# A change to a kernel

A Trainium2 kernel in Tile for eight cores. Each change is traced through the code before it is run; then its result is given, and at the end why.

## The inputs

From the reference program:

~~~python
D_MODEL = 1024
BATCH = 1
SEQ = 1024
DEPTH = 1
MEM_LEN = 256
DIFF_HEADS = 8
DIFF_HEAD_DIM = 64
DIFF_V_DIM = 2 * DIFF_HEAD_DIM
DIFF_QK_WIDTH = DIFF_HEADS * 2 * DIFF_HEAD_DIM
DIFF_WIDTH = DIFF_HEADS * DIFF_V_DIM
CONV_WIDTH = D_MODEL
CONV_K = 3
MEM_HEADS = 4
MEM_HEAD_DIM = 256
MEM_WIDTH = MEM_HEADS * MEM_HEAD_DIM
N_BRANCH = 3
D_FF = 4 * D_MODEL
Q_BLOCK = 128
NORM_EPS = 1e-6
MASK_VALUE = -1e30
SPLIT_SIZES = (DIFF_QK_WIDTH, DIFF_QK_WIDTH, DIFF_WIDTH, 3 * CONV_WIDTH, MEM_WIDTH, N_BRANCH * D_MODEL)
SPLIT_POINTS = tuple(int(v) for v in np.cumsum(SPLIT_SIZES)[:-1])
PROJ_WIDTH = int(sum(SPLIT_SIZES))
kernel_name = "hybrid_diffattn_shortconv_memxattn_block"
_drawn_inputs = setup_float32
def setup_float32(seed: int = 0) -> dict:
    key = jax.random.key(0)
    ks = jax.random.split(key, 26)
    f32 = jnp.float32
    L = DEPTH
    def nrm(k, shape, scale):
        return jax.random.normal(k, shape, f32) * scale
    def gain(k, shape):
        return 1.0 + 0.05 * jax.random.normal(k, shape, f32)
    return {
        'x': nrm(ks[0], (BATCH, SEQ, D_MODEL), 1.0),
        'mem': nrm(ks[1], (BATCH, MEM_LEN, D_MODEL), 1.0),
        'norm_mix_g': gain(ks[2], (L, D_MODEL)),
        'norm_mem_g': gain(ks[3], (L, D_MODEL)),
        'w_in': nrm(ks[4], (L, D_MODEL, PROJ_WIDTH), D_MODEL ** -0.5),
        'b_gate': nrm(ks[5], (L, N_BRANCH * D_MODEL), 0.1),
        'q_norm_g': gain(ks[6], (L, DIFF_HEAD_DIM)),
        'k_norm_g': gain(ks[7], (L, DIFF_HEAD_DIM)),
        'lam_q1': nrm(ks[8], (L, DIFF_HEAD_DIM), 0.1),
        'lam_k1': nrm(ks[9], (L, DIFF_HEAD_DIM), 0.1),
        'lam_q2': nrm(ks[10], (L, DIFF_HEAD_DIM), 0.1),
        'lam_k2': nrm(ks[11], (L, DIFF_HEAD_DIM), 0.1),
        'subln_g': gain(ks[12], (L, DIFF_V_DIM)),
        'w_attn_o': nrm(ks[13], (L, DIFF_WIDTH, D_MODEL), DIFF_WIDTH ** -0.5),
        'conv_w': nrm(ks[14], (L, CONV_K, CONV_WIDTH), CONV_K ** -0.5),
        'w_conv_o': nrm(ks[15], (L, CONV_WIDTH, D_MODEL), CONV_WIDTH ** -0.5),
        'w_mem_kv': nrm(ks[16], (L, D_MODEL, 2 * MEM_WIDTH), D_MODEL ** -0.5),
        'mq_norm_g': gain(ks[17], (L, MEM_HEAD_DIM)),
        'mk_norm_g': gain(ks[18], (L, MEM_HEAD_DIM)),
        'w_mem_o': nrm(ks[19], (L, MEM_WIDTH, D_MODEL), MEM_WIDTH ** -0.5),
        'w_o': nrm(ks[20], (L, D_MODEL, D_MODEL), D_MODEL ** -0.5),
        'norm_mlp_g': gain(ks[21], (L, D_MODEL)),
        'w_mlp_in': nrm(ks[22], (L, D_MODEL, D_FF), D_MODEL ** -0.5),
        'w_mlp_out': nrm(ks[23], (L, D_FF, D_MODEL), D_FF ** -0.5),
    }
def setup_float32(seed=0):
    import zlib
    import numpy as np
    out = dict(_drawn_inputs(seed))
    spreads = {}
    factors = {'norm_mem_g': 8.0,
     'k_norm_g': 2.818,
     'lam_k1': 24.24,
     'lam_q2': 8.0,
     'subln_g': 12.867,
     'mq_norm_g': 8.0,
     'mk_norm_g': 8.0,
     'norm_mlp_g': 3.69}
    for name, (base, spread) in spreads.items():
        noise = np.random.default_rng([zlib.crc32(name.encode()), seed]).standard_normal(out[name].shape)
        drawn = base * np.exp(spread * noise) if base else spread * noise
        out[name] = __import__('jax').numpy.asarray(drawn.astype(out[name].dtype))
    for name, factor in factors.items():
        out[name] = (out[name] * factor).astype(out[name].dtype)
    return out
def setup_inputs():
    return {k: jnp.asarray(v).astype(jnp.bfloat16) for k, v in setup_float32(0).items()}
~~~

## The kernel

This version passes the check below.

~~~python
from concourse import bass, mybir
import concourse.tile as tile
AF = mybir.ActivationFunctionType
ALU = mybir.AluOpType
X = mybir.AxisListType.X
BF = mybir.dt.bfloat16
F32 = mybir.dt.float32
HF = mybir.dt.float16
ALL = ("core_a", "core_b", "hbm")
EPS = 1e-6
def input_shard_spec():
    return {
        "x": (None, ALL, None),
        "conv_w": (None, None, ALL),
        "mem": (None, "hbm", None),
    }
def kernel(tc: tile.TileContext, ins: dict, outs: list) -> None:
    nc = tc.nc
    out = outs[0]
    pe, act, dve, pool, sp = nc.tensor, nc.scalar, nc.vector, nc.gpsimd, nc.sync
    pid_s = sp.partition_id()
    pid_p = pool.partition_id()
    from contextlib import ExitStack
    with ExitStack() as es:
        cst = es.enter_context(tc.sbuf_pool(name="cst", bufs=1))
        wbp = es.enter_context(tc.sbuf_pool(name="wbp", bufs=11))
        wrk = es.enter_context(tc.sbuf_pool(name="wrk", bufs=2))
        psS = es.enter_context(tc.psum_pool(name="psS", bufs=2))
        psM = es.enter_context(tc.psum_pool(name="psM", bufs=2))
        psT = es.enter_context(tc.psum_pool(name="psT", bufs=1))
        psO = es.enter_context(tc.psum_pool(name="psO", bufs=1))
        ET = mybir.EngineType
        hT = [cst.tile([128, 2, 8, 2, 128], HF, name=f"hT{i}") for i in range(2)]
        kvA = cst.tile([128, 8, 512], HF, name="G")
        cm = cst.tile([128, 2, 8, 128], HF, name="cm")
        cvA, mmA = cm[:, 0], cm[:, 1]
        atA = cst.tile([128, 8, 128], HF, name="atA")
        gzA = cst.tile([128, 8, 3, 128], HF, name="gzA")
        ces = es.enter_context(ExitStack())
        cc = ces.enter_context(
            tc.collective(
                replica_groups=[list(range(8))],
                shared_outs=[t[:] for t in (*hT, kvA, cm, atA, gzA)],
                sems=9,
            )
        )
        def gather(dst, src, sem, wait=True):
            inc = cc.remote_dma_broadcast_einops(dst, src, remote_sem=sem, repeat="R p f -> S p R f")
            if wait:
                cc.wait_inc(sem, inc, acquire=[dst])
            return lambda: cc.wait_inc(sem, inc, acquire=[dst])
        def a2a(dst, src, sem):
            inc = cc.remote_dma_broadcast_einops(dst, src, remote_sem=sem, rearrange="R P S F -> S P R F")
            cc.wait_inc(sem, inc, acquire=[dst])
        def dep(a, b, why):
            tc.add_manual_dep(a.ins, b.ins.name, mybir.DependencyInfo(mybir.DependencyClass.Sync, mybir.DependencyReason.DATA), reason=why)
        xo = cst.tile([128, 1024], BF, name="xo")
        memx = wbp.tile([128, 1024], BF, name="wb")
        sp.dma_start(out=xo[:], in_=ins["x"][0])
        sp.dma_start(out=memx[:], in_=ins["mem"][0])
        act.preload_act_table_set("natural_log_exp_and_others")
        prA = cst.tile([16, 128], BF, name="prA")
        act.dma_start(out=prA[0:8, :], in_=ins["norm_mix_g"][0].rearrange("(j p) -> j p", p=128))
        act.dma_start(out=prA[8:16, :], in_=ins["norm_mem_g"][0].rearrange("(j p) -> j p", p=128))
        NPR = 23
        prB = cst.tile([NPR, 128], BF, name="prB")
        head = pid_s // 2
        win = ins["w_in"][0].rearrange("(k p) c -> p k c", p=128)
        wkv = ins["w_mem_kv"][0].rearrange("(k p) c -> p k c", p=128)
        w4 = [wbp.tile([128, 4096], BF, name="wb")]
        wm = wbp.tile([128, 2, 8, 256], BF, name="wb")
        wmk, wmv = wm[:, 0], wm[:, 1]
        w4 += [wbp.tile([128, 4096], BF, name="wb") for _ in range(2)]
        wt = {}
        def load_in(n, off, wd, ti, o, col):
            wt[n] = w4[ti][:, o * 1024:(o + wd) * 1024].rearrange("p (k c) -> p k c", k=8)
            return sp.dma_start(out=wt[n], in_=win[:, :, bass.ds(col + off, 128 * wd)])
        c1, c2, c3 = pid_s * 128, head * 256, pid_s * 384
        sp.dma_start(out=wmk, in_=wkv[:, :, bass.ds(head * 256, 256)])
        load_in("k", 1024, 1, 0, 0, c1)
        sp.dma_start(out=prB[17:19, :], in_=ins["mq_norm_g"][0].rearrange("(j p) -> j p", p=128))
        sp.dma_start(out=prB[19:21, :], in_=ins["mk_norm_g"][0].rearrange("(j p) -> j p", p=128))
        for r, n in ((14, "q_norm_g"), (15, "k_norm_g")):
            sp.dma_start(out=prB[r:r + 1, :].rearrange("o (c d) -> o c d", c=2), in_=ins[n][0:1, None, :].to_broadcast([1, 2, 64]))
        sp.dma_start(out=prB[0:3, :], in_=ins["b_gate"][0, bass.ds(c3, 384)].rearrange("(b c) -> b c", b=3))
        early = [load_in("q", 0, 1, 0, 1, c1), load_in("v", 2048, 1, 0, 2, c1)]
        early.append(sp.dma_start(out=wmv, in_=wkv[:, :, bass.ds(head * 256 + 1024, 256)]))
        early += [load_in("xc", 3072, 1, 1, 0, c1), load_in("gc", 5120, 1, 1, 1, c1), load_in("qm", 6144, 2, 1, 2, c2)]
        early += [load_in("g", 7168, 3, 2, 0, c3), load_in("gb", 4096, 1, 2, 3, c1)]
        big = {}
        chain = list(early)
        todo = []
        for n in ("w_mem_o", "w_conv_o", "w_attn_o", "w_o"):
            for i in range(2):
                todo.append(((n, i), ins[n][0].rearrange("(k p) c -> p k c", p=128)[:, i * 4:i * 4 + 4]))
        for i in range(8):
            todo.append((("w1", i), ins["w_mlp_in"][0].rearrange("(k p) c -> p k c", p=128)[:, :, i * 512:i * 512 + 512]))
        for i in range(8):
            todo.append((("w2", i // 4, i % 4), ins["w_mlp_out"][0].rearrange("(k p) c -> p k c", p=128)[:, i % 4 * 8:i % 4 * 8 + 8, i // 4 * 512:i // 4 * 512 + 512]))
        def load_big(*tags, after=None):
            for tag in tags:
                key, src = todo.pop(0)
                t = cst.tile([128, 4096], BF, name=tag) if tag else wbp.tile([128, 4096], BF, name="wb")
                d = sp.dma_start(out=t[:], in_=src)
                dep(d, chain[-2], "few loads in flight")
                if after:
                    dep(d, after, "exchanges first")
                chain.append(d)
                big[key] = t
        onef = cst.tile([128, 128], F32, name="onef")
        dve.memset(onef[:], 1.0)
        ident = cst.tile([128, 128], BF, name="ident")
        pool.affine_select(out=ident[:], in_=onef[:], compare_op=ALU.is_equal, fill=0.0, base=0, pattern=[[-1, 128]], channel_multiplier=1)
        idh = cst.tile([128, 128], HF, name="idh")
        pool.affine_select(out=idh[:], in_=onef[:], compare_op=ALU.is_equal, fill=0.0, base=0, pattern=[[-1, 128]], channel_multiplier=1)
        for r, c, n in ((21, 0, "lam_q1"), (21, 1, "lam_q2"), (22, 0, "lam_k1"), (22, 1, "lam_k2")):
            pool.dma_start(out=prB[r:r + 1, c * 64:c * 64 + 64], in_=ins[n][0:1, :])
        pool.dma_start(out=prB[16:17, :], in_=ins["subln_g"][0].rearrange("(j p) -> j p", p=128))
        pool.dma_start(out=prB[11:14, :], in_=ins["conv_w"][0])
        pool.dma_start(out=prB[3:11, :], in_=ins["norm_mlp_g"][0].rearrange("(j p) -> j p", p=128))
        mask = cst.tile([128, 128], BF, name="mask")
        dve.memset(mask[:], 0.0)
        pool.affine_select(out=mask[:], in_=mask[:], compare_op=ALU.is_ge, fill=-1e30, base=0, pattern=[[-1, 128]], channel_multiplier=1)
        o256 = cst.tile([128, 128], BF, name="o256")
        dve.memset(o256[:], 1.0 / 256)
        obd = cst.tile([128, 128], BF, name="obd")
        dve.memset(obd[:], 0.0)
        dve.memset(obd[0:64, 0:64], 1.0 / 64)
        dve.memset(obd[64:128, 64:128], 1.0 / 64)
        o128 = cst.tile([128, 128], BF, name="o128")
        dve.memset(o128[:], 1.0 / 128)
        epst = cst.tile([128, 1], F32, name="epst")
        dve.memset(epst[:], EPS)
        B4 = cst.tile([128, 4, 1024], HF, name="B")
        q0, q1, kn = B4[:, 0], B4[:, 1], B4[:, 2]
        v = B4[:, 3].rearrange("p (a b) -> p a b", a=8)
        dve.memset(q0[64:128, :], 0.0)
        dve.memset(q1[0:64, :], 0.0)
        def rsqrt(dst, src, scale=1.0, bias=None):
            act.activation(out=dst, in_=src, func=AF.Ln, scale=scale, bias=epst[:] if bias is None else bias)
            act.activation(out=dst, in_=dst, func=AF.Exp, scale=-0.5)
        ms = ces.enter_context(ExitStack())
        ms.enter_context(tc.manual_schedule(engines={ET.PE, ET.Activation, ET.DVE, ET.Pool}))
        EF = [cst.tile([128, 4, 1024], HF, name=n) for n in "EF"]
        junk = EF[0][:, 0]
        ss = cst.tile([128, 4], F32, name="ss")
        rs = cst.tile([128, 4], F32, name="rs")
        dg = cst.tile([128, 3, 128], HF, name="dg")
        gA = cst.tile([128, 16], F32, name="gA")
        A4 = cst.tile([128, 4, 1024], HF, name="A")
        memT = A4[:, 0].rearrange("p (b c) -> p b c", b=8)
        qmT, sqm = A4[:, 2].rearrange("p (a b) -> p a b", a=2), A4[:, 3].bitcast(BF).rearrange("p (a b) -> p a b", a=2)
        pw = psM.tile([128, 128], F32, name="pm")
        def warm(n):
            for i in range(n):
                pe.matmul(pw[:], lhsT=o256[:], rhs=o256[:], start=True, stop=True)
        warm(24)
        dve.scalar_tensor_tensor(EF[0][:, 1, 0:512], xo[:, 0:512], 1.0, xo[:, 0:512], ALU.mult, ALU.mult, accum_out=ss[:, 0:1])
        act.activation(out=junk[:, 0:512], in_=xo[:, 512:1024], func=AF.Square, accum_out=ss[:, 1:2])
        dve.tensor_scalar(ss[:, 2:3], ss[:, 0:1], 1.0 / 1024, EPS, ALU.mult, ALU.add)
        rsqrt(rs[:, 0:1], ss[:, 1:2], 1.0 / 1024, ss[:, 2:3])
        pt = psM.tile([128, 16], BF, name="pm")
        pe.transpose(pt[:], prA[:], ident[0:16, 0:16])
        dve.tensor_copy(gA[:], pt[:])
        xT = cst.tile([128, 8, 128], BF, name="xT")
        px = psO.tile([128, 8, 128], BF, name="po")
        for k in range(8):
            pe.transpose(px[:, k], xo[:, k * 128:k * 128 + 128], ident[:])
        dve.tensor_scalar(dg[:, 0], ident[:], rs[:, 0:1], None, ALU.mult)
        hTo = cst.tile([128, 8, 128], HF, name="hTo")
        hp = []
        for hf in range(2):
            pt = (psM, psT)[hf].tile([128, 4, 128], F32, name=("pm", "pt")[hf])
            hp.append(pt)
            for j in range(4):
                k = hf * 4 + j
                pe.matmul(pt[:, j], lhsT=xo[:, k * 128:(k + 1) * 128], rhs=dg[:, 0], start=True, stop=True)
        warm(4)
        def own(c):
            h = dve.tensor_tensor(hTo[:, c * 2:c * 2 + 2], hp[c // 2][:, c % 2 * 2:c % 2 * 2 + 2], gA[:, c * 2:c * 2 + 2, None].to_broadcast([128, 2, 128]), ALU.mult)
            waits.append(gather(hT[c // 2][:, c % 2].rearrange("p R k r -> p R (k r)"), hTo[:, c * 2:c * 2 + 2].rearrange("p k r -> p (k r)"), cc.sems[(0, 1, 6, 7)[c]], False))
            return h
        waits = []
        act.activation(out=junk, in_=memx[:], func=AF.Square, accum_out=ss[:, 3:4])
        rsqrt(rs[:, 1:2], ss[:, 3:4], 1.0 / 1024)
        holds = [own(0), own(1)]
        dve.tensor_scalar(dg[:, 1], ident[:], rs[:, 1:2], None, ALU.mult)
        mp = [psS.tile([128, 4, 128], F32, name="S") for _ in range(2)]
        for k in range(8):
            pe.matmul(mp[k // 4][:, k % 4], lhsT=memx[:, k * 128:(k + 1) * 128], rhs=dg[:, 1], start=True, stop=True)
        warm(6)
        holds += [own(2), own(3)]
        for w in waits:
            w()
        dve.tensor_tensor(memT[:, 0:4], mp[0][:], gA[:, 8:12, None].to_broadcast([128, 4, 128]), ALU.mult)
        for k in range(4, 8):
            act.mul(memT[:, k], mp[1][:, k - 4], gA[:, 8 + k:9 + k])
        holds.append(dve.tensor_copy(xT[:], px[:]))
        for i, d in enumerate(early):
            dep(d, holds[0] if i == 0 else holds[4] if i < 3 else early[i - 3], "gather first")
        def hrows(k, h0, nR):
            return hT[k // 4][:, k // 2 % 2, h0:h0 + nR, k % 2, :]
        kvS = cst.tile([128, 512], HF, name="mmS")
        sq = wrk.tile([128, 2, 128], BF, name="sqk")
        pk = psM.tile([128, 2, 128], F32, name="pm")
        for d in range(2):
            for i, k in enumerate((0, 1, 2, 3, 4, 5, 6, 7)):
                pe.matmul(pk[:, d], lhsT=wmk[:, k, d * 128:d * 128 + 128], rhs=memT[:, k], start=i == 0, stop=i == 7)
        act.activation(out=sq[:], in_=pk[:], func=AF.Square)
        warm(8)
        pK = psS.tile([128, 2, 512], F32, name="S")
        pQ = psS.tile([128, 2, 512], F32, name="S")
        def qk(c, ns):
            for p, n in ns:
                for h in range(2):
                    for k in (c * 2, c * 2 + 1):
                        pe.matmul(p[:, h], lhsT=wt[n][:, k], rhs=hrows(k, 4 * h, 4), start=k == 0, stop=k == 7)
        qk(0, ((pK, "k"),))
        qk(1, ((pK, "k"),))
        gB = cst.tile([128, NPR], F32, name="gB")
        pt = psT.tile([128, NPR], BF, name="pt")
        pe.transpose(pt[:], prB[:], ident[0:NPR, 0:NPR])
        dve.tensor_copy(gB[:], pt[:])
        sm = cst.tile([128, 16], F32, name="sm")
        dve.scalar_tensor_tensor(sm[:, 0:1], gB[:, 14:15], 0.125, gB[:, 15:16], ALU.mult, ALU.mult)
        dve.scalar_tensor_tensor(sm[:, 1:3], gB[:, 17:19], 1.0 / 16, gB[:, 19:21], ALU.mult, ALU.mult)
        dve.tensor_scalar(sm[:, 3:4], gB[:, 16:17], 0.8, None, ALU.mult)
        lp = cst.tile([128, 2], F32, name="lp")
        dve.memset(lp[:], 0.0)
        dve.tensor_tensor(lp[0:64, 0:1], gB[0:64, 21:22], gB[0:64, 22:23], ALU.mult)
        dve.tensor_tensor(lp[64:128, 1:2], gB[64:128, 21:22], gB[64:128, 22:23], ALU.mult)
        pn = psM.tile([128, 128], F32, name="pm")
        for d in range(2):
            pe.matmul(pn[:], lhsT=o256[:], rhs=sq[:, d], start=d == 0, stop=d == 1)
        rk = wrk.tile([128, 128], F32, name="rk")
        rsqrt(rk[:], pn[:])
        for d in range(2):
            dve.scalar_tensor_tensor(kvS[:, d * 128:d * 128 + 128], pk[:, d], sm[:, 1 + d:2 + d], rk[:], ALU.mult, ALU.mult)
        ms.close()
        ms.enter_context(tc.manual_schedule(engines={ET.PE}))
        def proj(p, lhs, h, ks=range(8)):
            for k in ks:
                pe.matmul(p, lhsT=lhs[:, k], rhs=hrows(k, 4 * h, 4), start=k == 0, stop=k == 7)
        for c in range(2):
            qk(c, ((pQ, "q"),))
        for c in range(2, 4):
            qk(c, ((pK, "k"), (pQ, "q")))
        def squares(p, sk):
            for h in range(2):
                act.activation(out=sk[h], in_=p[:, h], func=AF.Square)
            return sk
        def vproj(h, p):
            for t in range(4):
                for k in range(8):
                    pe.matmul(p[:, t], lhsT=hrows(k, h * 4 + t, 1).rearrange("p a r -> p (a r)"), rhs=wt["v"][:, k], start=k == 0, stop=k == 7)
            dve.tensor_copy(v[:, h * 4:h * 4 + 4], p[:])
        def inv(ps, sqs):
            rr = []
            for p, x in zip(ps, sqs):
                pe.matmul(p[:], lhsT=obd[:], rhs=x, start=True, stop=True)
            for p in ps:
                r = wrk.tile([128, 512], F32, name="rk")
                rr.append(r)
                act.activation(out=r[:], in_=p[:], func=AF.Ln, bias=epst[:])
            for r in rr:
                act.activation(out=r[:], in_=r[:], func=AF.Exp, scale=-0.5)
            return rr
        def qnorm(g, r):
            cs = slice(g * 512, g * 512 + 512)
            dve.tensor_tensor(q0[0:64, cs], pQ[0:64, g], r[0:64, :], ALU.mult)
            dve.tensor_tensor(q1[64:128, cs], pQ[64:128, g], r[64:128, :], ALU.mult)
        sk, sqq = squares(pK, [wrk.tile([128, 512], BF, name="sqk")[:] for _ in range(2)]), squares(pQ, [EF[1][:, h].bitcast(BF)[:, 0:512] for h in range(2)])
        pl = psM.tile([128, 2], F32, name="pm")
        pe.matmul(pl[:], lhsT=onef[:], rhs=lp[:], start=True, stop=True)
        act.activation(out=sm[:, 4:6], in_=pl[:], func=AF.Exp)
        dve.scalar_tensor_tensor(sm[:, 6:7], sm[:, 5:6], -0.2, sm[:, 4:5], ALU.add, ALU.subtract)
        nlam = sm[:, 6:7]
        pv = psT.tile([128, 256], F32, name="pt")
        for k in range(8):
            pe.matmul(pv[:], lhsT=memT[:, k], rhs=wmv[:, k], start=k == 0, stop=k == 7)
        dve.tensor_copy(kvS[:, 256:512], pv[:])
        gather(kvA[:], kvS[:], cc.sems[8])
        rr = inv([psM.tile([128, 512], F32, name="pm") for _ in range(2)], sk)
        for h in range(2):
            dve.scalar_tensor_tensor(kn[:, h * 512:h * 512 + 512], pK[:, h], sm[:, 0:1], rr[h][:], ALU.mult, ALU.mult)
        vproj(0, psO.tile([128, 4, 128], F32, name="po"))
        (r,) = inv([psT.tile([128, 512], F32, name="pt")], [sqq[1]])
        qnorm(1, r)
        vproj(1, psM.tile([128, 4, 128], F32, name="pm"))
        (r,) = inv([psM.tile([128, 512], F32, name="pm")], [sqq[0]])
        qnorm(0, r)
        pX = psO.tile([128, 512], F32, name="po")
        proj(pX[:], wt["xc"], 0)
        xsv = {0: wrk.tile([128, 512], HF, name="xs")}
        act.copy(xsv[0][:], pX[:])
        ms.close()
        load_big(*[None] * 9)
        hTq = cst.tile([128, 8, 8, 64], HF, name="hTq")
        par = pid_p % 2
        for k in range(8):
            pool.tensor_copy(hTq[:, k], hT[k // 4][:, k // 2 % 2, :, k % 2, bass.ds(par * 64, 64)])
        kmT = cst.tile([128, 2, 256], HF, name="kmT")
        vm = cst.tile([128, 2, 256], HF, name="vm")
        pair = kvA[:, bass.ds(pid_p // 2 * 2, 2)]
        pool.tensor_copy(kmT.rearrange("p d (a m) -> p a d m", a=2), pair[:, :, 0:256].rearrange("p a (d m) -> p a d m", d=2))
        vmc = pool.tensor_copy(vm[:], pair[:, :, 256:512])
        icv = cst.tile([128, 2050], HF, name="icv")
        inner, cv = icv[:, 0:1026], icv[:, 1026:2050]
        dve.memset(inner[:, 0:2], 0.0)
        G4 = cst.tile([128, 4096], HF, name="G")
        gzS = G4[:, 0:3072].rearrange("p (s b r) -> p s b r", s=8, b=3)
        pTm = G4[:, 3072:4096].rearrange("p (m q) -> p m q", m=2)
        cvS = cst.tile([128, 8, 128], HF, name="cvS")
        mmS = cst.tile([128, 8, 2, 64], HF, name="mmS")
        rqm = cst.tile([128, 4], F32, name="rqm")
        def f_xc(h):
            p = psM.tile([128, 512], F32, name="pm")
            proj(p[:], wt["xc"], h)
            xsv[h] = wrk.tile([128, 512], HF, name="xs")
            act.copy(xsv[h][:], p[:])
        def f_gc(h):
            p = psM.tile([128, 512], F32, name="pm")
            proj(p[:], wt["gc"], h)
            dve.tensor_tensor(inner[:, 2 + h * 512:514 + h * 512], p[:], xsv[h][:], ALU.mult)
            if h:
                tap = cst.tile([128, 2, 1024], F32, name="tap")
                dep(pool.tensor_scalar(tap[:, 0], inner[:, 0:1024], gB[:, 11:12], None, ALU.mult), vmc, "memory first")
                pool.tensor_scalar(tap[:, 1], inner[:, 1:1025], gB[:, 12:13], None, ALU.mult)
                pool.tensor_tensor(tap[:, 0], tap[:, 0], tap[:, 1], ALU.add)
                pool.tensor_scalar(tap[:, 1], inner[:, 2:1026], gB[:, 13:14], None, ALU.mult)
                pool.tensor_tensor(cv, tap[:, 0], tap[:, 1], ALU.add)
        def f_gb(h):
            p = psM.tile([128, 4, 128], F32, name="pm")
            proj(p.rearrange("p a b -> p (a b)"), wt["gb"], h)
            dve.tensor_tensor(cvS[:, h * 4:h * 4 + 4], p[:], cv[:, h * 512:h * 512 + 512].rearrange("p (a b) -> p a b", a=4), ALU.mult)
            if h:
                a2a(cvA, cvS[:], cc.sems[2])
        def f_g(br, h):
            p = psM.tile([128, 4, 128], F32, name="pm")
            proj(p.rearrange("p a b -> p (a b)"), wt["g"][:, :, br * 128:br * 128 + 128], h)
            act.activation(out=gzS[:, h * 4:h * 4 + 4, br], in_=p[:], func=AF.Identity, bias=gB[:, br:br + 1])
            if br == 2 and h:
                a2a(gzA.rearrange("p s b r -> p s (b r)"), gzS.rearrange("p s b r -> p s (b r)"), cc.sems[5])
        def f_qm(d):
            p = psM.tile([128, 512], F32, name="pm")
            for k in range(8):
                pe.matmul(p[:], lhsT=wt["qm"][:, k, d * 128:d * 128 + 128], rhs=hTq[:, k].rearrange("p a b -> p (a b)"), start=k == 0, stop=k == 7)
            act.activation(out=sqm[:, d], in_=p[:], func=AF.Square)
            dve.tensor_copy(qmT[:, d], p[:])
            if d:
                load_big(None, "hTq")
        pms = {}
        def f_mS(t2):
            if t2 == 0:
                pr = psM.tile([128, 4], F32, name="pm")
                for t in range(4):
                    for d in range(2):
                        pe.matmul(pr[:, t:t + 1], lhsT=sqm[:, d, t * 128:t * 128 + 128], rhs=o256[:, 0:1], start=d == 0, stop=d == 1)
                rsqrt(rqm[:], pr[:])
            S = psM.tile([128, 2, 256], F32, name="pm")
            nm = wrk.tile([128, 2], F32, name="nmm")
            ls = wrk.tile([128, 2], F32, name="lsm")
            for u in range(2):
                t = t2 * 2 + u
                for d in range(2):
                    pe.matmul(S[:, u], lhsT=qmT[:, d, t * 128:t * 128 + 128], rhs=kmT[:, d], start=d == 0, stop=d == 1)
            dve.tensor_reduce(nm[:], S[:], X, ALU.max, negate=True)
            dve.tensor_tensor(nm[:], nm[:], rqm[:, t2 * 2:t2 * 2 + 2], ALU.mult)
            pm = wrk.tile([128, 2, 256], HF, name="pmm")
            for u in range(2):
                t = t2 * 2 + u
                act.activation(out=pm[:, u], in_=S[:, u], func=AF.Exp, scale=rqm[:, t:t + 1], bias=nm[:, u:u + 1], accum_out=ls[:, u:u + 1])
            pms[t2] = pm, ls
        def f_mT(t2):
            pm, ls = pms[t2]
            dve.reciprocal(ls[:], ls[:])
            ptm = psT.tile([128, 2, 2, 128], HF, name="pt")
            for u in range(2):
                dve.tensor_scalar(pm[:, u], pm[:, u], ls[:, u:u + 1], None, ALU.mult)
                for m in range(2):
                    pe.transpose(ptm[:, m, u], pm[:, u, m * 128:m * 128 + 128], idh[:])
            act.copy(pTm[:, :, t2 * 256:t2 * 256 + 256], ptm.rearrange("p m u q -> p m (u q)"))
        def f_mO():
            for e in range(2):
                p = psM.tile([128, 512], F32, name="pm")
                for m in range(2):
                    pe.matmul(p[:], lhsT=vm[:, m, e * 128:e * 128 + 128], rhs=pTm[:, m], start=m == 0, stop=m == 1)
                act.copy(mmS[:, :, e, :], p.rearrange("p (s r) -> p s r", r=64))
            a2a(mmA, mmS.rearrange("p s e r -> p s (e r)"), cc.sems[3])
            load_big("tap", "A")
        F = [(f_gc, 0), (f_xc, 1), (f_gc, 1), (f_qm, 0), (f_qm, 1), (f_g, 0, 0), (f_mS, 0), (f_g, 0, 1), (f_mS, 1), (f_g, 1, 0),
             (f_mT, 0), (f_g, 1, 1), (f_mT, 1), (f_gb, 0), (f_mO,), (f_gb, 1), (f_g, 2, 0), (f_g, 2, 1)]
        plan = {7: (1, 1), 6: (1, 1), 5: (1, 1), 4: (1, 2), 3: (1, 1), 2: (1, 1), 1: (1, 2), 0: (1, 1)}
        assert sum(a + b for a, b in plan.values()) == len(F)
        def fill(n):
            for _ in range(n):
                f, *a = F.pop(0)
                f(*a)
        atS = cst.tile([128, 8, 128], HF, name="atS")
        pos = {}
        def scores(t):
            n = (t + 1) * 128
            m = n - 128
            w = EF[t % 2]
            nm = wrk.tile([128, 2], F32, name="nm")
            ls = wrk.tile([128, 2], F32, name="ls")
            if t < 4:
                S2 = psS.tile([128, 2, 512], F32, name="S")
            for c, qt in enumerate((q0, q1)):
                S = S2[:, c] if t < 4 else psS.tile([128, 1024], F32, name="S")
                lh = qt[:, t * 128:t * 128 + 128]
                for c0 in range(0, m, 512):
                    e = min(m, c0 + 512)
                    pe.matmul(S[:, c0:e], lhsT=lh, rhs=kn[:, c0:e], start=True, stop=True)
                pe.matmul(S[:, m:n], lhsT=lh, rhs=kn[:, m:n], start=True, stop=False)
                pe.matmul(S[:, m:n], lhsT=ident[:], rhs=mask[:], start=False, stop=True)
                if t >= 4:
                    dve.tensor_reduce(nm[:, c:c + 1], S[:, 0:n], X, ALU.max, negate=True)
                    act.activation(out=w[:, c, 0:n], in_=S[:, 0:n], func=AF.Exp, bias=nm[:, c:c + 1], accum_out=ls[:, c:c + 1])
            if t < 4:
                dve.tensor_reduce(nm[:], S2[:, :, 0:n], X, ALU.max, negate=True)
                for c in range(2):
                    act.activation(out=w[:, c, 0:n], in_=S2[:, c, 0:n], func=AF.Exp, bias=nm[:, c:c + 1], accum_out=ls[:, c:c + 1])
            return ls
        def combine(t, ls):
            n = (t + 1) * 128
            w = EF[t % 2]
            dve.reciprocal(ls[:], ls[:])
            dve.tensor_scalar(w[:, 0, 0:n], w[:, 0, 0:n], ls[:, 0:1], None, ALU.mult)
            dve.tensor_scalar(w[:, 1, 0:n], w[:, 1, 0:n], ls[:, 1:2], nlam, ALU.mult, ALU.mult)
            dve.tensor_tensor(w[:, 2, 0:n], w[:, 0, 0:n], w[:, 1, 0:n], ALU.add)
        def flip(t):
            w = EF[t % 2]
            pt = psT.tile([128, 8, 128], HF, name="pt")
            for b in range(t + 1):
                pe.transpose(pt[:, b], w[:, 2, b * 128:b * 128 + 128], idh[:])
            aT = w[:, 3].rearrange("p (a b) -> p a b", a=8)
            if t % 2 == 0:
                act.copy(aT[:, 0:t + 1], pt[:, 0:t + 1])
            else:
                dve.tensor_copy(aT[:, 0:t + 1], pt[:, 0:t + 1])
        def av(t):
            aT = EF[t % 2][:, 3].rearrange("p (a b) -> p a b", a=8)
            if t % 4 == 3:
                pos[t // 4] = psO.tile([128, 4, 128], F32, name="po")
            po = pos[t // 4]
            for b in range(t + 1):
                pe.matmul(po[:, t % 4], lhsT=v[:, b], rhs=aT[:, b], start=b == 0, stop=b == t)
        def subln_sq(o):
            so = wrk.tile([128, 512], BF, name="sqk")
            act.activation(out=so[:], in_=o, func=AF.Square)
            return so
        def subln(t, o, so):
            p2 = psM.tile([128, 512], F32, name="pm")
            pe.matmul(p2[:], lhsT=o128[:], rhs=so[:], start=True, stop=True)
            r = wrk.tile([128, 512], F32, name="rk")
            rsqrt(r[:], p2[:])
            return dve.scalar_tensor_tensor(atS[:, t:t + 4].rearrange("p a b -> p (a b)"), o, sm[:, 3:4], r[:], ALU.mult, ALU.mult)
        mmv = mmA.rearrange("p (h b) (e r) -> p h e b r", b=2, e=2)
        def oproj(p, n, src, js):
            for i, j in enumerate(js):
                for k in range(8):
                    w = big[n, k // 4].rearrange("p (k c) -> p k c", k=4)
                    pe.matmul(p[:, i], lhsT=w[:, k % 4, j * 128:j * 128 + 128], rhs=src(k), start=k == 0, stop=k == 7)
        mem_src, conv_src, attn_src = (lambda k: mmv[:, k // 2, k % 2]), (lambda k: cvA[:, k]), (lambda k: atA[:, k])
        for t in range(7, -1, -1):
            ls = scores(t)
            fill(plan[t][0])
            if t < 7:
                flip(t + 1)
            fill(plan[t][1])
            if t < 7:
                av(t + 1)
            if t == 3:
                o4 = hTo[:, 0:4].rearrange("p a b -> p (a b)")
                dve.tensor_copy(o4, pos[1].rearrange("p a b -> p (a b)"))
            combine(t, ls)
        ms.enter_context(tc.manual_schedule(engines={ET.PE}))
        so = subln_sq(o4)
        flip(0)
        subln(4, o4, so)
        pMm = psS.tile([128, 8, 128], F32, name="S")
        pCv = psS.tile([128, 8, 128], F32, name="S")
        oproj(pMm[:, 0:1], "w_mem_o", mem_src, range(0, 1))
        av(0)
        o0 = pos[0].rearrange("p a b -> p (a b)")
        so = subln_sq(o0)
        oproj(pMm[:, 1:4], "w_mem_o", mem_src, range(1, 4))
        last_at = subln(0, o0, so)
        oproj(pMm[:, 4:8], "w_mem_o", mem_src, range(4, 8))
        ms.close()
        a2a(atA[:], atS[:], cc.sems[4])
        load_big(None, None, "hT0", "hT1", "B", "E", "F", after=last_at)
        gate = gzA.rearrange("p s b r -> p (s b) r").rearrange("p (b k) r -> p b k r", b=3)
        for br in (2, 1, 0):
            act.activation(out=gate[:, br], in_=gate[:, br], func=AF.Sigmoid)
        oproj(pCv, "w_conv_o", conv_src, range(8))
        xgT = cst.tile([128, 8, 128], BF, name="hTo")
        gm = gB[:, 3:11]
        dve.tensor_tensor(xgT[:], xT[:], gm[:, :, None].to_broadcast([128, 8, 128]), ALU.mult)
        load_big(None, None)
        mg = cst.tile([128, 8, 128], BF, name="mg")
        dve.tensor_tensor(mg[:], pMm[:], gate[:, 2], ALU.mult)
        tmp = cst.tile([128, 8, 128], BF, name="mmS")
        dve.tensor_tensor(tmp[:], pCv[:], gate[:, 1], ALU.mult)
        dve.tensor_tensor(mg[:], mg[:], tmp[:], ALU.add)
        banks = [(psM, "pm"), (psM, "pm"), (psO, "po"), (psT, "pt")]
        for g in range(4):
            p = banks[g][0].tile([128, 2, 128], F32, name=banks[g][1])
            oproj(p, "w_attn_o", attn_src, (g * 2, g * 2 + 1))
            tmp = wrk.tile([128, 2, 128], BF, name="xs")
            dve.tensor_tensor(tmp[:], p[:], gate[:, 0, g * 2:g * 2 + 2], ALU.mult)
            dve.tensor_tensor(mg[:, g * 2:g * 2 + 2], mg[:, g * 2:g * 2 + 2], tmp[:], ALU.add)
        load_big(None, None)
        x2, x2g, sx, x2r = (cst.tile([128, 8, 128], BF, name=n) for n in ("cvS", "atS", "mmS", "icv"))
        for g in range(4):
            p = banks[g][0].tile([128, 2, 128], F32, name=banks[g][1])
            oproj(p, "w_o", lambda k: mg[:, k], (g * 2, g * 2 + 1))
            for u in range(2):
                j = g * 2 + u
                dve.scalar_tensor_tensor(x2g[:, j], p[:, u], gm[:, j:j + 1], xgT[:, j], ALU.mult, ALU.add)
            dve.tensor_tensor(x2[:, g * 2:g * 2 + 2], p[:], xT[:, g * 2:g * 2 + 2], ALU.add)
        hid = cst.tile([128, 32, 128], BF, name="G")
        for i in range(8):
            w = big["w1", i].rearrange("p (k c) -> p k c", k=8)
            p = psM.tile([128, 4, 128], F32, name="pm")
            for j in range(4):
                for k in range(8):
                    pe.matmul(p[:, j], lhsT=w[:, k, j * 128:j * 128 + 128], rhs=x2g[:, k], start=k == 0, stop=k == 7)
            rl = wrk.tile([128, 4, 128], BF, name="xs")
            act.activation(out=rl[:], in_=p[:], func=AF.Relu)
            dve.tensor_tensor(hid[:, i * 4:i * 4 + 4], rl[:], rl[:], ALU.mult)
            if i == 1:
                act.activation(out=sx[:], in_=x2[:], func=AF.Square)
                pt = psT.tile([128, 8, 128], BF, name="pt")
                for k in range(8):
                    pe.transpose(pt[:, k], x2[:, k], ident[:])
                act.copy(x2r[:], pt[:])
            if i == 2:
                pq = psO.tile([128, 1], F32, name="po")
                for k in range(8):
                    pe.matmul(pq[:], lhsT=sx[:, k], rhs=o256[:, 0:1], start=k == 0, stop=k == 7)
                r2 = cst.tile([128, 1], F32, name="r2")
                dve.tensor_scalar(r2[:], pq[:], 0.25, EPS, ALU.mult, ALU.add)
                dve.reciprocal(r2[:], r2[:])
        x2f = x2r.rearrange("p k c -> p (k c)")
        assert not todo
        oX, oY = cst.tile([128, 2, 8, 256], BF, name="hTq"), cst.tile([128, 2, 8, 256], BF, name="tap")
        outA = [oX[:, 0], oX[:, 1], oY[:, 1, :, 0:128], oY[:, 0], oY[:, 1, :, 128:256]]
        ces.close()
        cc = es.enter_context(
            tc.collective(replica_groups=[list(range(8))], shared_outs=[oX[:], oY[:]], sems=5, stream="fin"))
        orow = cst.tile([128, 1024], BF, name="mg")
        ov = out[0].rearrange("(r p) c -> p r c", p=128)
        for i, (c0, c1) in enumerate(((0, 256), (256, 512), (512, 640), (640, 896), (896, 1024))):
            nh = c0 // 512
            p = psM.tile([128, 512], F32, name="pm")
            for k in range(32):
                w = big["w2", nh, k // 8].rearrange("p (k c) -> p k c", k=8)
                pe.matmul(p[:, 0:c1 - c0], lhsT=hid[:, k], rhs=w[:, k % 8, c0 - nh * 512:c1 - nh * 512], start=k == 0, stop=k == 31)
            dve.scalar_tensor_tensor(orow[:, c0:c1], p[:, 0:c1 - c0], r2[:], x2f[:, c0:c1], ALU.mult, ALU.add)
            gather(outA[i], orow[:, c0:c1], cc.sems[i])
            sp.dma_start(out=ov[:, :, c0:c1], in_=outA[i])
~~~

## The check

Each version is built for the chip and then run in the instruction-level simulator with its race detector on. The run must end, and the outputs must be finite and agree with the reference within bounds. A version can fail by a data race, a semaphore race, a deadlock, NaN or inf, wrong values, a read of memory that it has not written, or a refusal by the build. The simulator fills memory that was never written with NaN and refuses most reads of bytes that still belong to an earlier tile. Tile gives a tile its slot at its first write; tiles of one tag take their slots in the order in which the code first writes them, while other ready work may be reordered; a deadlock over slots is found when the kernel is built.

## Change 1, to the kernel above

~~~diff
--- before.py
+++ after.py
@@ -1,5 +1,7 @@
 from concourse import bass, mybir
 import concourse.tile as tile
+from concourse.libnrt import PhysicalAddress
+from concourse.replica_groups import get_dma_mask_from_physical, logical_to_physical_core_id
 AF = mybir.ActivationFunctionType
 ALU = mybir.AluOpType
 X = mybir.AxisListType.X
@@ -559,5 +561,15 @@
                 w = big["w2", nh, k // 8].rearrange("p (k c) -> p k c", k=8)
                 pe.matmul(p[:, 0:c1 - c0], lhsT=hid[:, k], rhs=w[:, k % 8, c0 - nh * 512:c1 - nh * 512], start=k == 0, stop=k == 31)
             dve.scalar_tensor_tensor(orow[:, c0:c1], p[:, 0:c1 - c0], r2[:], x2f[:, c0:c1], ALU.mult, ALU.add)
-            gather(outA[i], orow[:, c0:c1], cc.sems[i])
+            if i < 4:
+                gather(outA[i], orow[:, c0:c1], cc.sems[i])
+            else:
+                for arm in tc.SwitchCoreId([ET.Pool]):
+                    me = arm.logical % 8
+                    phys = [logical_to_physical_core_id(arm.logical - me + r, arm.node_id_4) for r in range(8)]
+                    masks = [get_dma_mask_from_physical(q, phys[0]) for q in phys]
+                    dst = PhysicalAddress.from_phys(phys[0], node_id=arm.node_id_4)
+                    cc.remote_dma(outA[i][:, me], orow[:, c0:c1], remote_sem=cc.sems[i], pid=dst.pnc, routing_id=dst.rid, dma_engine_mask=masks[me])
+                    if me == 0:
+                        cc.wait_inc(cc.sems[i], sum(bin(q).count("1") for q in masks), acquire=[outA[i]])
             sp.dma_start(out=ov[:, :, c0:c1], in_=outA[i])
~~~

### Trace

1. The diff, hunk by hunk.
 - Hunk 1 adds two imports: `PhysicalAddress`, and `get_dma_mask_from_physical` with `logical_to_physical_core_id`. No buffer is touched.
 - Hunk 2 keeps `gather(outA[i], orow[:, c0:c1], cc.sems[i])` for i = 0 to 3.
 - Hunk 2 also replaces the i = 4 gather by a Pool switch over core ids. Each arm calls `cc.remote_dma` from `orow[:, 896:1024]` into `outA[4][:, me]`, addressed to `phys[0]`, with `cc.sems[4]`. Only the `me == 0` arm calls `cc.wait_inc(..., acquire=[outA[i]])`.
 - The store `sp.dma_start(out=ov[:, :, c0:c1], in_=outA[i])` is unchanged and stays outside the switch. No pool tag, PSUM bank or tile size changes.

2. Shapes of the new transfer.
 `outA` is `[oX[:, 0], oX[:, 1], oY[:, 1, :, 0:128], oY[:, 0], oY[:, 1, :, 128:256]]`. Entry 4 therefore has shape [128, 8, 128], and `[:, me]` gives [128, 128].
 The source `orow[:, 896:1024]` is [128, 128] in BF, as is `oY`. The destination partitions come from dim 0 and each run is 128 elements, or 256 bytes. Shapes and types agree, with no cast.
 The row index is also right. The view `"(r p) c -> p r c"` puts row block r at position r, and core r computes its own 128 rows, so `me` selects the correct block on the receiver.

3. Do the addresses name the intended receiver?
 With eight cores `me = arm.logical % 8`, so `arm.logical - me` is 0 and `phys` lists ranks 0 to 7. `dst` is built from `phys[0]` in every arm.
 For me = 0 the copy goes to the core itself, for me = 3 to block 3 on core 0, and for me = 7 to block 7 on core 0. All eight blocks of core 0's `outA[4]` are covered, and no two senders share a block.
 No arm has a destination other than `phys[0]`.

4. Can core 0's wait pass early, or never?
 The wait amount is `sum(bin(q).count("1") for q in masks)`, one count per set engine bit of each sender's mask. Each sender passes `dma_engine_mask=masks[me]`, so the eight senders' masks are exactly the eight summed.
 If each participating engine posts one increment, the full sum means that all eight blocks have landed. The Trainium skill's page on DMA says that only the full count shows that all the data is there.
 How `remote_dma` counts a masked transfer is in the builder and is not printed. On the printed arithmetic the count matches, and `cc.sems[4]` has no other user in the collective of `sems=5`. Nothing here points to a wrong count.

5. Is the source ready and kept?
 `dve.scalar_tensor_tensor(orow[:, c0:c1], ...)` writes columns 896 to 1023 before the switch, and Tile records `orow` as an input of the remote copy. No later line writes `orow`. That closes the sender side on all eight cores.

6. Who writes `outA[4]` on cores 1 to 7 before the store reads it?
 In the version before, `gather` used a broadcast: `cc.remote_dma_broadcast_einops(dst, src, ..., repeat="R p f -> S p R f")`. Every core received all eight blocks and then waited on the semaphore.
 After the change, by step 3, every destination is core 0. On core 3, say, nothing sends into `oY[:, 1, :, 128:256]`.
 The earlier gathers do not cover these bytes. i = 2 fills `oY[:, 1, :, 0:128]`, i = 3 fills `oY[:, 0]`, and i = 0 and 1 fill `oX`. Of the 8192 bytes of `oY` per partition, the missing ones are eight runs of 256 bytes, or 2048 bytes. The first run begins at element 2048 + 128 = 2176.

7. Does the store run on those cores?
 `sp.dma_start(out=ov[:, :, c0:c1], in_=outA[i])` is indented in the `for i` loop, after the `if/else`, and is not inside `if me == 0`. Every core executes it for i = 4 and reads all of `outA[4]`.
 On core 3 that reads the 2048 bytes per partition that no copy wrote under this tile.

8. What lies in those bytes?
 `oY` has the tag `tap` in pool `cst`, where `bufs=1`. Its slot first held `tap`, F32 of [2, 1024], 8192 bytes. `load_big("tap", "A")` then put a BF tile of 4096 elements there, also 8192 bytes.
 The `todo` order gives the content. The first nine loads end with `("w1", 0)`, the pair in `f_qm` takes `("w1", 1)` and `("w1", 2)`, and so `tap` receives `("w1", 3)`.
 The bytes on cores 1 to 7 are thus the old weight tile of MLP block 3, last read by PE at i = 3 of the MLP loop. They are not NaN, but they belong to an earlier tile. The simulator refuses such a read.

9. Could the missing wait make this a race or a hang first?
 No core sends into cores 1 to 7 for this chunk, so there is no concurrent write for their store to race with. Their arms contain no wait on `cc.sems[4]`, and nothing increments that semaphore there, so no unsatisfied wait arises.
 On core 0 the store follows the `acquire=[outA[i]]` of its wait. Neither ordering fault precedes the stale read.

10. Could declaring `oY` as a shared output count as writing it?
 `shared_outs=[oX[:], oY[:]]` names the tiles as destinations for remote writes. If the bookkeeping did hand over ownership there, the store on cores 1 to 7 would put w1 weights in columns 896 to 1023 of their `out`, which are finite wrong values. Whether the check compares those cores' outputs is not printed.

11. Weighing.
 The transfer to core 0 is consistent in shape, index and count. The fault is on the seven other cores. The store of chunk 4 reads 2048 bytes per partition that no sender writes, in a slot last holding `("w1", 3)`. It is met on every schedule.
 The forecast is a refusal of that read of another tile's bytes. Wrong values come second, if ownership is tracked less finely. A pass would need the stale read to be tolerated and only core 0's output to be compared.

Verdict before the run: it reads memory that it has not written, or goes out of bounds (chance of passing: 10 in 100).

### Result

The version read memory that it had not written, or went out of bounds.

~~~text
concourse.bass_interp.WorkerFailure: Worker process crashed during simulation: 2 (exit code 1), 3 (exit code 1), 4 (exit code 1), 6 (exit code 1), 7 (exit code 1), 8 (exit code 1)
Worker 2 raised RuntimeError: Attempt to read data for sbuf tensor tap_1649 (id: 134) accessed memory that's potentially conflicting with
- tap_920 (line 105, id: 93)
(The other workers' errors are in this exception's `raised`, and on stderr.)
~~~

## Why change 1 failed

Another version passed the same check. Against the failing version:

~~~diff
--- before.py
+++ after.py
@@ -549,6 +549,7 @@
         assert not todo
         oX, oY = cst.tile([128, 2, 8, 256], BF, name="hTq"), cst.tile([128, 2, 8, 256], BF, name="tap")
         outA = [oX[:, 0], oX[:, 1], oY[:, 1, :, 0:128], oY[:, 0], oY[:, 1, :, 128:256]]
+        pool.memset(outA[4], 0.0)
         ces.close()
         cc = es.enter_context(
             tc.collective(replica_groups=[list(range(8))], shared_outs=[oX[:], oY[:]], sems=5, stream="fin"))
~~~

The message names `tap_1649`, the new `oY`, read where bytes still belong to `tap_920`, a tile made in `load_big`. By the order of `todo` that is the weight tile `("w1", 3)`, since `load_big("tap", "A")` follows nine plus two loads. Both use tag `tap` in `cst` with `bufs=1`.

The failing version sends chunk 4 with `cc.remote_dma(outA[i][:, me], ...)` to `phys[0]` only. The store `sp.dma_start(out=ov[:, :, c0:c1], in_=outA[i])` stands after the switch, so every core reads `outA[4]`. On cores 1 to 7 nobody wrote those 8 runs of 256 bytes, 2048 bytes per partition. The message names only the tiles, but of the lines that read `oY` this store alone reads bytes that no copy filled, and writing those bytes is all that the repair adds. By the settled rule for switches, the join pads the other arms up to core 0's count, so their stores run rather than hang. In the first kernel the broadcast `gather` filled all eight blocks on every core.

The repair's `pool.memset(outA[4], 0.0)` writes those bytes under the new name. It silences the check: cores 1 to 7 then store zeros in columns 896 to 1023, and the pass implies those values are likely not compared. On a chip, by the code, the failing version would store old weights in those places (not run), wrong but apparently just as uncompared, so only the checker objects.

The trace in hindsight. Steps 6 to 8 decided it: one destination, a store on every core, and a slot last held by `("w1", 3)`; the message names two tiles of exactly that tag. The recount holds: 8 × 256 = 2048 bytes, first element 2176.

Step 9 is false in "nothing increments that semaphore there": the join pads the arms without an announcement up to core 0's total. Its conclusion, no hang, stands.

Step 4 rested on an unprinted counting rule for masked sends. The result settles step 10: naming `oY` in `shared_outs` does not count as writing it. The later pass, with zeros on seven cores, makes it likely that only core 0's columns 896 to 1023 are compared.

To carry over. When a broadcast to all cores becomes a send to one core, check every later read of the destination that all cores still execute: on the others the bytes keep the slot's earlier tile, and listing the tile in `shared_outs` does not write them.
